# A change to a kernel

A Trainium2 kernel in raw Bass. Each change is traced through the code before it is run; then its result is given, and at the end why.

## The inputs

From the reference program:

~~~python
D_MODEL = 1024
BATCH = 1
SEQ = 1024
DEPTH = 1
GRID_W = 64
CTX_LEN = 256
HEAD_DIM = 64
N_Q_HEADS = 12
N_KV_HEADS = 4
Q_PER_KV = N_Q_HEADS // N_KV_HEADS
ATTN_WIDTH = N_Q_HEADS * HEAD_DIM
KV_WIDTH = N_KV_HEADS * HEAD_DIM
N_FOURIER_GROUPS = 4
FOURIER_GROUP_DIM = 64
FOURIER_WIDTH = N_FOURIER_GROUPS * FOURIER_GROUP_DIM
MIX_WIDTH = FOURIER_WIDTH + ATTN_WIDTH
IN_WIDTH = FOURIER_WIDTH + ATTN_WIDTH + 2 * KV_WIDTH
Q_BLOCK = 128
ROPE_BASE = 10000.0
N_EXPERTS = 16
EC_CAPACITY_FACTOR = 2
D_EXPERT = 2048
N_MOD = 6
NORM_EPS = 1e-6
kernel_name = "hymba_fnet_gqa_ec_moe_dit"
_drawn_inputs = setup_inputs
def setup_inputs(seed: int = 0) -> dict:
    key = jax.random.key(seed)
    ks = jax.random.split(key, 20)
    f32 = jnp.float32
    nrm = lambda k, shp, s: jax.random.normal(k, shp, f32) * s
    return {
        "x": nrm(ks[0], (BATCH, SEQ, D_MODEL), 1.0),
        "c": nrm(ks[1], (BATCH, D_MODEL), 1.0),
        "ctx": nrm(ks[2], (BATCH, CTX_LEN, D_MODEL), 1.0),
        "c_ctx": nrm(ks[3], (D_MODEL,), 1.0),
        "w_mod": nrm(ks[4], (DEPTH, D_MODEL, N_MOD * D_MODEL), 0.5 * D_MODEL ** -0.5),
        "b_mod": nrm(ks[5], (DEPTH, N_MOD * D_MODEL), 0.02),
        "norm_mix_g": 1.0 + nrm(ks[6], (DEPTH, D_MODEL), 0.1),
        "norm_ffn_g": 1.0 + nrm(ks[7], (DEPTH, D_MODEL), 0.1),
        "w_in": nrm(ks[8], (DEPTH, D_MODEL, IN_WIDTH), D_MODEL ** -0.5),
        "w_four": nrm(ks[9], (DEPTH, N_FOURIER_GROUPS, FOURIER_GROUP_DIM, FOURIER_GROUP_DIM), FOURIER_GROUP_DIM ** -0.5),
        "q_norm_g": 1.0 + nrm(ks[10], (DEPTH, HEAD_DIM), 0.1),
        "k_norm_g": 1.0 + nrm(ks[11], (DEPTH, HEAD_DIM), 0.1),
        "w_out": nrm(ks[12], (DEPTH, MIX_WIDTH, D_MODEL), MIX_WIDTH ** -0.5),
        "w_router": nrm(ks[13], (DEPTH, D_MODEL, N_EXPERTS), D_MODEL ** -0.5),
        "w_gate": nrm(ks[14], (DEPTH, N_EXPERTS, D_MODEL, D_EXPERT), D_MODEL ** -0.5),
        "w_up": nrm(ks[15], (DEPTH, N_EXPERTS, D_MODEL, D_EXPERT), D_MODEL ** -0.5),
        "w_down": nrm(ks[16], (DEPTH, N_EXPERTS, D_EXPERT, D_MODEL), D_EXPERT ** -0.5),
        "final_norm_g": 1.0 + nrm(ks[17], (D_MODEL,), 0.1),
    }
def setup_inputs(seed=0):
    import zlib
    import numpy as np
    out = dict(_drawn_inputs(seed))
    spreads = {}
    factors = {'ctx': 8.0,
     'c_ctx': 3.504,
     'b_mod': 4.156,
     'norm_mix_g': 4.409,
     'norm_ffn_g': 3.05,
     'q_norm_g': 8.0,
     'k_norm_g': 8.0}
    for name, (base, spread) in spreads.items():
        noise = np.random.default_rng([zlib.crc32(name.encode()), seed]).standard_normal(out[name].shape)
        drawn = base * np.exp(spread * noise) if base else spread * noise
        out[name] = __import__('jax').numpy.asarray(drawn.astype(out[name].dtype))
    for name, factor in factors.items():
        out[name] = (out[name] * factor).astype(out[name].dtype)
    return out
~~~

## The kernel

This version passes the check below. Parts that the changes do not touch are left out, as marked.

~~~python
from contextlib import ExitStack
import numpy as np
import concourse.bass as bass
from concourse import mybir
P = 128
D = 1024
N = 1024
L = 256
HD = 64
NQ, NKV = 12, 4
REP = NQ // NKV
FG, FD = 4, 64
FW = FG * FD
QW, KW = NQ * HD, NKV * HD
IN = FW + QW + 2 * KW
QK = QW + KW
NH = NQ + NKV
E = 16
# ... lines 19 to 23 left out
KD = D // P
# ... lines 25 to 27 left out
HALF = N // 2
UC = 512
UM = 256
H2 = 32
EH = H2 + E
SCALE = HD ** -0.5 * HD
# ... lines 34 to 38 left out
AX = mybir.AxisListType.X
INPUTS = ["x", "c", "ctx", "c_ctx", "b_mod", "norm_mix_g", "norm_ffn_g", "w_four",
          "q_norm_g", "k_norm_g", "w_out", "w_router", "final_norm_g"]
def constants():
    n, m = np.arange(N // 2)[:, None], np.arange(N // 2)[None, :]
    m = np.concatenate([m[:, 0::2], m[:, 1::2]], 1)
    turn = 2 * np.pi * ((n * m) % N) / N
# ... lines 46 to 50 left out
    scale = 1 / np.sqrt(N * FD)
    two = np.eye(P // FD)
# ... lines 53 to 69 left out
def build(nc, a, out):
# ... lines 71 to 73 left out
    def sem(name):
        return ctx.enter_context(nc.semaphore(name))
    def sb(name, shape, dt=F32, where=ctx):
        return where.enter_context(nc.sbuf_tensor(name, shape, dt))
# ... lines 78 to 81 left out
    w_mod, w_in = a["w_mod"], a["w_in"]
# ... lines 83 to 88 left out
    with ctx:
        psum = ctx.enter_context(nc.psum_tensor("banks", [P, 8, 512], F32))
        ident = sb("ident", [P, P])
        ones = sb("ones", [P, P])
        G1, SH2, SC2, G2 = range(4)
# ... lines 94 to 100 left out
        rows = ctx.enter_context(nc.sbuf_tensor("rows", [P, 4, D], F32, side="right"))
        aff = ctx.enter_context(nc.sbuf_tensor("aff", [E, N], F32, side="right"))
        cand = ctx.enter_context(nc.sbuf_tensor("cand", [EH, N // 2], F32, side="right"))
# ... lines 104 to 110 left out
def nc_phase_a(nc, sem, a, psum, ident, ones, eps_c, ks, vs, f_tok, q_d, mod_d, x_d, ctx_d, w_mod, w_in):
# ... lines 112 to 115 left out
    NCH = IN // UC
    CW = KD * UC
    QUARTER = KD * UM // 4
    RING = 3
# ... lines 120 to 137 left out
    g_qk = at("a_g_qk", [P, 2, HD], F32, small)
# ... lines 139 to 168 left out
    XT, PJ, QT, MB = 0, 2, 5, 7
# ... lines 170 to 177 left out
    with nc.Block() as block:
# ... lines 179 to 274 left out
        def _(act):
# ... lines 276 to 278 left out
            def square(n):
# ... lines 280 to 282 left out
                act.activation(psum[:, XT:XT + 2, :].rearrange("p a n -> p (a n)"), xt[:, :], ACT.Square, accum_out=stat[:, n % 2, 0:1]).then_inc(s["ss_done"], 1)
            def normal(n):
                act.wait_ge(s["rstd_done"], n + 1)
                act.activation(xt[:, :], xt[:, :], ACT.Identity, scale=stat[:, n % 2, 2:3]).then_inc(s["xn_done"], 1)
            def turn(n, half):
                j = 0 if lat(n) else 1
                act.wait_ge(s["xT_done"], 2 * n + half + 1)
                if half == 0:
                    after(act, s["pj2"], n - 1)
                    if n == 0:
                        act.wait_ge(s["cols_done"], 2)
                for k in range(4 * half, 4 * half + 4):
                    i = act.activation(h_f[n % 2][:, k, :], psum[:, XT + half, k % 4 * P:(k % 4 + 1) * P], ACT.Identity,
                                       scale=mod_col[:, 0, j, k:k + 1], bias=mod_col[:, 1, j, k:k + 1])
                i.then_inc(s["hf_done"], 1)
            def high(n):
                act.wait_ge(s["hf_done"], 2 * n + 2)
                act.activation(h_hi[n % 2][:, :, :], h_f[n % 2][:, :, :], ACT.Copy).then_inc(s["hh_done"], 1)
            def weights(c, half):
# ... lines 302 to 308 left out
                act.activation(w_hi[:, c, k, :], w_raw[:, c, k, :], ACT.Copy).then_inc(s["wh_done"], 1)
            def out1(n):
# ... lines 311 to 313 left out
                act.activation(prj[:, 256:768], psum[:, PJ + 1, :], ACT.Copy).then_inc(s["ev1"], 1)
            def out0(n):
                act.wait_ge(s["pj0"], n + 1)
                act.activation(f_tok[:, n, :], psum[:, PJ, 0:FW], ACT.Copy)
                act.activation(prj[:, 0:256], psum[:, PJ, FW:UC], ACT.Copy).then_inc(s["ev0"], 1)
            def out2(n):
# ... lines 320 to 324 left out
                act.activation(vs[:, n, :, 0, :], psum[:, PJ + 2, KW:2 * KW].rearrange("p (h d) -> p h d", d=HD), ACT.Copy).then_inc(s["ev2"], 1)
            def queries(n):
                after(act, s["k_out"], 64 * n)
                after(act, s["q_out"], 32 * min(n, TL))
                for b in range(0 if lat(n) else 1, 2):
                    c0 = 0 if lat(n) or b == 0 else 2 * P
                    act.wait_ge(s["qt_done"], qt_count(n) + (b + 1 if lat(n) else 1))
                    act.activation(qst[:, 4 * b + c0 // P:4 * b + 4, 0, :],
                                   psum[:, QT + b, c0:].rearrange("p (h n) -> p h n", n=P), ACT.Copy).then_inc(s["qhi_done"], 1)
            def row(n):
                act.wait_ge(s["row_mm"], n + 1)
                after(act, s["row_out"], 16 * n)
                act.activation(mrow[:, :], psum[0:1, MB, :], ACT.Copy).then_inc(s["row_ev"], 1)
            def spectra():
                for i in range(2):
                    for c in range(2):
                        act.wait_ge(s["g_mm"], 2 * i + c + 1)
                        act.activation(gt[:, c, i, i:HALF], psum[:, 2 * c + i, i:HALF], ACT.Copy).then_inc(s["gt_done"], 1)
                        if i == 1:
                            act.activation(mid[:, c:c + 1], psum[:, 2 * c + 1, 0:1], ACT.Copy).then_inc(s["mid_done"], 1)
            def mixed():
                for c in range(2):
                    act.wait_ge(s["y_mm"], 3 * c + 1)
                    act.activation(y_t[:, c, 0:HALF].rearrange("p (j b) -> p b j", b=2),
                                   psum[:, 2 * c, :].rearrange("p (b j) -> p b j", b=2), ACT.Copy).then_inc(s["y_done"], 1)
# ... lines 350 to 355 left out
            for i, u in enumerate(ON_PE):
                act.wait_ge(s["unit_used"], i + 1)
                act.activation(c_rows[:, i * UM:(i + 1) * UM], psum[0:2, 2 + i % 2, 0:UM], ACT.Copy).then_inc(s["c_row_done"], 1)
# ... lines 359 to 371 left out
            for n in range(TS + 2):
# ... lines 373 to 384 left out
                if n + 1 < TS:
                    turn(n + 1, 0)
# ... lines 387 to 390 left out
                if n + 1 < TS:
                    turn(n + 1, 1)
# ... lines 393 to 399 left out
        def _(dve):
            order = [0]
            def link(ins):
                order[0] += 1
                ins.then_inc(s["dve_order"], 1)
                dve.wait_ge(s["dve_order"], order[0])
            def hv(ap):
                return ap.rearrange("p (h d) -> p h d", d=HD)
            def weights(c, half):
                dve.wait_ge(s["wh_done"], w_parts(c) + half + 1)
                k = slice(4 * half, 4 * half + 4)
                dve.tensor_tensor(w_lo[:, c, k, :], w_raw[:, c, k, :], w_hi[:, c, k, :].bitcast(F32), ALU.subtract).then_inc(s["wl_done"], 1)
            def low(n):
                dve.wait_ge(s["hh_done"], n + 1)
                dve.tensor_tensor(h_lo[n % 2][:, :, :], h_f[n % 2][:, :, :], h_hi[n % 2][:, :, :].bitcast(F32), ALU.subtract).then_inc(s["hl_done"], 1)
            def values(n):
                dve.wait_ge(s["ev2"], n + 1)
                dve.tensor_tensor(vs[:, n, :, 1, :], hv(psum[:, PJ + 2, KW:2 * KW]), vs[:, n, :, 0, :].bitcast(F32), ALU.subtract).then_inc(s["v_done"], 1)
# ... lines 418 to 423 stand in the diff
                dve.tensor_tensor(hv(qkn[:, QW:QK]), hv(prj[:, QW:QK]),
                                  g_qk[:, 1, :].unsqueeze(1).broadcast_to([P, NKV, HD]), ALU.mult).then_inc(s["g_done"], 1)
            def sums(n):
                c0, h0 = (0, 0) if lat(n) else (QW, NQ)
                dve.wait_ge(s["sq_done"], n + 1)
                dve.tensor_reduce(ss[:, 0, h0:NH], hv(sq[:, c0:QK]), AX, ALU.add).then_inc(s["ss16_done"], 1)
            def rotate(n):
                c0, h0 = (0, 0) if lat(n) else (QW, NQ)
                dve.wait_ge(s["rstd16_done"], n + 1)
                ins = dve.tensor_tensor(hv(qkn[:, c0:QK]), hv(qkn[:, c0:QK]),
                                        ss[:, 0, h0:NH].unsqueeze(2).broadcast_to([P, NH - h0, HD]), ALU.mult)
                if not lat(n):
                    ins.then_inc(s["rope_done"], 1)
                    return
                link(ins)
# ... lines 439 to 443 left out
                for half in range(2):
                    tab = rope[:, 1, t, :].rearrange("p (g s d) -> p g s d", g=2, s=2)[:, :, half, :]
                    ins = dve.tensor_tensor(r5[:, :, :, half, :], q5[:, :, :, 1 - half, :],
                                            tab.unsqueeze(1).broadcast_to([P, NH, 2, HD // 4]), ALU.mult)
                link(ins)
                link(dve.tensor_tensor(hv(qkn[:, :]), hv(qkn[:, :]), rope[:, 0, t, :].unsqueeze(1).broadcast_to([P, NH, HD]), ALU.mult))
                dve.tensor_tensor(qkn[:, :], qkn[:, :], sq[:, :], ALU.add).then_inc(s["rope_done"], 1)
            def queries(n):
                for b in range(0 if lat(n) else 1, 2):
                    c0 = 0 if lat(n) or b == 0 else 2 * P
                    dve.wait_ge(s["qhi_done"], qt_count(n) + (b + 1 if lat(n) else 1))
                    j = slice(4 * b + c0 // P, 4 * b + 4)
# ... lines 456 to 463 left out
            def first_unit(i, u):
                last = [None, None]
                dve.wait_ge(unit_in[u], 16)
                for k in range(KD):
                    for j in range(2):
                        ins = weigh(first_acc[i][:, j, :], slot[u][:, k, :], c_sig[:, k, j:j + 1], last[j], k == 0)
                        if k == KD - 1 and j == 1:
                            ins.then_inc(s["first_used"], 1)
                        else:
                            order[0] += 1
                            ins.then_inc(s["dve_order"], 1)
                            last[j] = (s["dve_order"], order[0])
            last = [None, None]
            def modulation(n, half):
                if half == 0:
                    after(dve, s["row_mm"], n)
                for q in (2 * half, 2 * half + 1):
                    i = 4 * n + q
                    dve.wait_ge(ring_in[i % RING], 16 * (i // RING + 1))
                    for k in range(2):
                        for x in range(2):
                            ins = weigh(acc[:, x, :], ring[i % RING][:, x, k * UM:(k + 1) * UM], c_sig[:, 2 * q + k, 0:1],
                                        None if q == 0 and k == 0 else last[x], q == 0 and k == 0)
                            if k == 1 and x == 1:
                                ins.then_inc(s["mod_used"], 1)
                                last[x] = (s["mod_used"], i + 1)
                            else:
                                order[0] += 1
                                ins.then_inc(s["dve_order"], 1)
# ... lines 493 to 505 left out
            def mixed():
                for c in range(2):
                    dve.wait_ge(s["y_mm"], 3 * c + 2)
                    dve.tensor_copy(y_t[:, c, N - 2:HALF:-2], psum[:, AB[c], 1:HB])
                    dve.tensor_copy(y_t[:, c, N - 1:HALF:-2], psum[:, AB[c], HB:HALF]).then_inc(s["y_done"], 1)
                    dve.wait_ge(s["y_mm"], 3 * c + 3)
                    dve.tensor_copy(y_t[:, c, HALF:HALF + 1], psum[:, 2 * c + 1, 384:385]).then_inc(s["y_done"], 1)
# ... lines 513 to 519 left out
            for j in range(2):
                dve.tensor_tensor(mod_col[:, 1, j, :], cols[:, 0, j, :], bg_col[:, 0:KD], ALU.add)
                link(dve.tensor_tensor(mod_col[:, 0, j, :], cols[:, 1, j, :], bg_col[:, KD:2 * KD], ALU.add))
                dve.scalar_tensor_tensor(out=mod_col[:, 0, j, :], in0=mod_col[:, 0, j, :], scalar=1.0,
                                         in1=g_col, op0=ALU.add, op1=ALU.mult).then_inc(s["cols_done"], 1)
# ... lines 525 to 557 left out
        def _(pe):
            pe.wait_ge(s["ident_done"], 1)
            pe.wait_ge(s["small_in"], 16 * 4)
            pe.transpose(psum[:, 6, 0:5 * KD], vec[:, :], ident[0:5 * KD, 0:5 * KD]).then_inc(s["vec_t"], 1)
            pe.wait_ge(s["silu_done"], 1)
            def turn(n, half):
                pe.wait_ge(s["xn_done"], n + 1)
                after(pe, s["hf_done"], 2 * (n - 1) + half + 1 if n > 0 else 0)
                for k in range(4 * half, 4 * half + 4):
                    i = pe.transpose(psum[:, XT + half, k % 4 * P:(k % 4 + 1) * P], xt[:, k * P:(k + 1) * P], ident[:, :])
                i.then_inc(s["xT_done"], 1)
# ... lines 569 to 591 left out
            def row(n):
# ... lines 593 to 597 left out
                pe.matmul(psum[0:1, MB, :], ones[:, 0:1], acc[:, :, :].rearrange("p a n -> p (a n)"), start=True, stop=True).then_inc(s["row_mm"], 1)
# ... lines 599 to 616 left out
            def mixed():
                pe.wait_ge(s["ab_done"], 2)
                for c in range(2):
# ... lines 620 to 623 left out
                    pe.matmul(psum[:, AB[c], 1:HALF], ab[:, c, 2, :], gt[:, c, 1, 1:HALF], start=False, stop=True).then_inc(s["y_mm"], 1)
# ... lines 625 to 647 left out
            for n in range(TS):
# ... lines 649 to 653 left out
                else:
# ... lines 655 to 657 left out
                    turn(n + 1, 0)
                    project(n, 0)
                    turn(n + 1, 1)
# ... lines 661 to 678 left out
def nc_phase_b(nc, ctx, sem, sb, a, K, psum, ident, ones, rows, aff, cand, eps_c, ks, vs, y_t,
               q_d, mod_d, h2_d, acc_d, x_d):
    G1, SH2, SC2, G2 = range(4)
    B = ExitStack()
    wout = sb("wout", [P, KD, D], F32, B)
    wrt = sb("wrt", [P, KD, E], F32, B)
    qt = sb("qt", [P, NQ, 2, P], F32R, B)
    pr = [sb(f"pr{i}", [P, KEYS], F32, B) for i in range(6)]
    pth = sb("pth", [P, 4, REP * P], F32R, B)
    ptl = sb("ptl", [P, 4, REP * P], F32R, B)
    diag = [sb(f"diag{i}", [P, REP, P], F32, B) for i in range(2)]
    rbc = sb("rbc", [P, REP * P], F32, B)
# ... lines 691 to 698 stand in the diff
    x2 = sb("x2", [P, D], F32, B)
    h2 = sb("h2", [P, D], F32, B)
    junk2 = sb("junk2", [P, D], F32, B)
    h2t = sb("h2t", [P, KD, P], F32, B)
# ... lines 703 to 709 stand in the diff
    q_in = [sem(f"b_q_in{g}") for g in range(NKV)]
    CH = [(0, 512), (512, 1024), (1024, KEYS)]
    NCH = len(CH)
    NS = NCH * NQ
    KT = TS
    NT = KT * NKV
    PTB, OB, MB = 4, 6, 7
    MISC0 = 2
    EARLY, LATE = (0, 1, 2, 6, 7), (3, 4, 5)
    def bank_of(name, cur):
        return MB if cur else {"OP0": 0, "OP1": 1, "HT0": 2, "HT1": 3}[name]
    def misc(t, j):
        return j if isinstance(t, int) and t == 0 else MISC0 + 10 * (t - 1) + j
# ... lines 723 to 728 left out
    def use_numbers(prev, cur):
# ... lines 730 to 738 left out
        if prev:
            names += ["HT1", "RT", "AF"]
# ... lines 741 to 743 left out
    def items(i, prev, cur):
# ... lines 745 to 747 left out
        lo, hi = ((0, 4), (4, 7), (7, 10))[i % 3]
        return [KT * g + k for k in range(lo, hi)]
    def behind(t, i, prev, cur):
        if i == 0:
            return (t - 1, NQ - 1) if prev else None
        return (t, i - 1) if cur else None
    with nc.Block() as block:
        @block.sync
        def _(sp):
            def queries(t):
                for g in range(NKV):
                    if not (isinstance(t, int) and t == 0):
                        sp.wait_ge(s["s_done"], NS * (t - 1) + NCH * REP * (g + 1))
# ... lines 761 to 765 left out
            sp.dma_start(rows[:, :, :].rearrange("p a d -> p (a d)"), mod_d.partition_broadcast(P)).then_inc(s["rows_in"], 16)
            for dst, v in ((h2[:, :], a["b_mod"][0][2 * D:3 * D]), (junk2[:, :], a["b_mod"][0][3 * D:4 * D]), (h2t[:, :, :].rearrange("p k n -> p (k n)"), a["b_mod"][0][4 * D:5 * D]),
                           (xr[:, :], a["b_mod"][0][5 * D:6 * D]), (x2[:, :], a["norm_ffn_g"][0])):
                sp.dma_start(dst, v.partition_broadcast(P)).then_inc(s["rows_in"], 16)
            sp.dma_start(wrt[:, :, :], a["w_router"][0].rearrange("(k p) e -> p k e", p=P)).then_inc(s["w_in"], 16)
            wo = a["w_out"][0]
            for g in range(NKV):
                half = (g % 2) * HD
                sp.dma_start(wout[half:half + HD, 3 * (g // 2):3 * (g // 2) + REP, :],
                             wo[FW + g * REP * HD:FW + (g + 1) * REP * HD, :].rearrange("(r p) n -> p r n", p=HD)).then_inc(s["w_in"], 16)
            sp.dma_start(wout[:, 6:8, :], wo[0:FW, :].rearrange("(k p) n -> p k n", p=P)).then_inc(s["w_in"], 16)
            def step(t, prev, cur):
                if cur and prev:
                    queries(t)
                if prev:
                    if isinstance(t, int) and t == 1:
                        sp.wait_ge(s["rows_done"], 1)
                    after(sp, s["x2_done"], (t - 1) * 2)
# ... lines 784 to 790 stand in the diff
            sp.wait_ge(s["h2_out"], 16 * TL)
        @block.gpsimd
        def _(pool):
            def step(t, prev, cur):
                use = use_numbers(prev, cur)
                fl = flushes(prev, cur)
                if prev:
                    after(pool, s["x2_done"], 2 * (t - 1))
                    pool.tensor_copy(mix[:, 6:8, :], y_t[:, :, bass.ds((t - 1) * P, P)]).then_inc(s["ymix_done"], 1)
                for i in range(NQ):
                    if i in fl:
                        G = 4 * t + fl[i]
                        par, g = fl[i] % 2, fl[i] % 4
                        h = slice(par * HD, (par + 1) * HD)
                        pool.wait_ge(s["osum_done"], G + 1)
                        pool.wait_ge(s["misc_free"], misc(t, use[f"R{i}"]) + 1)
                        pool.tensor_tensor(mix[h, 3 * (g // 2):3 * (g // 2) + REP, :].rearrange("p r n -> p (r n)"),
                                           osum[h, :], rbc[h, :], ALU.mult).then_inc(s["mix_done"], 1)
# ... lines 809 to 815 stand in the diff
                        of_tile = use if i else use_numbers(not (isinstance(t, int) and t == 1), True)
                        if f"R{REP * g}" in of_tile:
                            pool.wait_ge(s["misc_mm"], misc(tb, of_tile[f"R{REP * g}"]) + 1)
                        pool.wait_ge(s["rden_done"], NKV * tb + g + 1)
                        pool.tensor_tensor(diag[g % 2][:, :, :], ident[:, :].unsqueeze(1).broadcast_to([P, REP, P]),
                                           rden[:, REP * g:REP * g + REP].unsqueeze(2).broadcast_to([P, REP, P]), ALU.mult).then_inc(s["diag_done"], 1)
                    if prev and i == 6:
                        pool.wait_ge(s["ss_done"], t)
                        pool.tensor_tensor(st2[:, 1:2], st2[:, 0:1], eps_c[:, 1:2], ALU.add).then_inc(s["mean"], 1)
                        pool.wait_ge(s["mean"], t)
                        pool.tensor_tensor(st2[:, 2:3], st2[:, 1:2], eps_c[:, 0:1], ALU.pow).then_inc(s["rstd_done"], 1)
            pool.memset(cand[:, :], 0.0).then_inc(s["cand_zero"], 1)
            pool.wait_ge(s["rows_in"], 16 * 6)
            for i, tmp in ((G1, h2[:, :]), (SH2, junk2[:, :]), (SC2, h2t[:, :, :].rearrange("p k n -> p (k n)")), (G2, xr[:, :])):
                pool.tensor_tensor(rows[:, i, :], rows[:, i, :], tmp, ALU.add).then_inc(s["bias_done"], 1)
            pool.wait_ge(s["bias_done"], 4)
            pool.tensor_scalar(rows[:, SC2, :], rows[:, SC2, :], 1.0, ROOT, ALU.add, ALU.mult).then_inc(s["scale_done"], 1)
            pool.wait_ge(s["scale_done"], 1)
            pool.tensor_tensor(rows[:, SC2, :], rows[:, SC2, :], x2[:, :], ALU.mult).then_inc(s["rows_done"], 1)
            schedule(step, pool)
        @block.scalar
        def _(act):
            def step(t, prev, cur):
                use = use_numbers(prev, cur)
                fl = flushes(prev, cur)
                for i in range(NQ):
                    its = items(i, prev, cur)
                    ex = behind(t, i, prev, cur)
                    for c in range(NCH + 1):
                        if ex and c < NCH:
# ... lines 846 to 857 stand in the diff
                            after(act, s["osum_done"], G)
                            if fl[i] % 2 == 0:
                                act.activation(oth[0:HD, :], psum[HD:P, OB, 0:REP * P], ACT.Copy).then_inc(s["oth_done"], 1)
                            else:
                                act.activation(oth[HD:P, :], psum[0:HD, OB, 0:REP * P], ACT.Copy).then_inc(s["oth_done"], 1)
                        if c < len(its):
                            k = its[c]
                            n = NT * t + k
                            act.wait_ge(s["t_done"], n + 1)
                            if not (isinstance(t, int) and t == 0 and k < 4):
                                act.wait_ge(s["pv_done"], n - 3)
                            act.activation(pth[:, k % 4, :], psum[:, PTB + k % 2, 0:REP * P], ACT.Copy).then_inc(s["hi_done"], 1)
                        if c == 0 and i in fl:
# ... lines 871 to 883 stand in the diff
                        act.activation(cand[0:E, :], aff[:, 0:HALF], ACT.Copy).then_inc(s["cand_done"], 1)
                        act.activation(cand[H2:EH, 0:HALF - P], aff[:, HALF:N - P], ACT.Copy).then_inc(s["cand_done"], 1)
                    if prev and i == 6:
# ... lines 887 to 909 stand in the diff
                    count[0] += 1
                    ins.then_inc(s["dve_order"], 1)
                    dve.wait_ge(s["dve_order"], base + count[0])
                for i in range(NQ):
                    its = items(i, prev, cur)
                    for c in range(NCH + 1):
# ... lines 916 to 926 stand in the diff
                            dve.tensor_tensor(ptl[:, k % 4, :], psum[:, PTB + k % 2, 0:REP * P], pth[:, k % 4, :].bitcast(F32),
                                              ALU.subtract).then_inc(s["lo_done"], 1)
                        if c == 0 and i in fl:
                            G = 4 * t + fl[i]
                            par = fl[i] % 2
                            h = slice(par * HD, (par + 1) * HD)
# ... lines 933 to 938 stand in the diff
                        hs = slice(REP * g, REP * g + REP)
                        dve.wait_ge(s["exp_done"], NS * tb + NCH * (h + 1))
                        ins = dve.tensor_reduce(den[:, hs, 3], den[:, hs, 0:3], AX, ALU.add)
                        if not (isinstance(tb, int) and tb == 0):
                            dve.wait_ge(s["diag_done"], NKV * (tb - 1) + g + 1)
                        ins.then_inc(s["op_sum"], 1)
                        dve.wait_ge(s["op_sum"], NKV * tb + g + 1)
                        dve.reciprocal(rden[:, hs], den[:, hs, 3]).then_inc(s["rden_done"], 1)
                    if prev and i in (4, 5):
                        j = i - 4
                        c = slice(j * 512, (j + 1) * 512)
                        dve.wait_ge(s["misc_mm"], misc(t, use[f"OP{j}"]) + 1)
# ... lines 951 to 956 left out
                        dve.tensor_tensor(x2[:, c], psum[:, bank_of(f"OP{j}", cur), :], rows[:, G1, c], ALU.mult).then_inc(s["misc_free"], 1)
                        dve.wait_ge(s["misc_free"], misc(t, use[f"OP{j}"]) + 1)
                        dve.tensor_tensor(x2[:, c], x2[:, c], xr[:, c], ALU.add).then_inc(s["x2_done"], 1)
                    if prev and i == 7:
                        dve.wait_ge(s["rstd_done"], t)
                        after(dve, s["h2_out"], 16 * (t - 1))
                        if not cur:
                            for c in (slice(0, 512), slice(512, D)):
                                chain(dve.scalar_tensor_tensor(out=h2[:, c], in0=x2[:, c], scalar=st2[:, 2:3], in1=rows[:, SC2, c],
                                                               op0=ALU.mult, op1=ALU.mult))
                                dve.tensor_tensor(h2[:, c], h2[:, c], rows[:, SH2, c], ALU.add).then_inc(s["h2b"], 1)
# ... lines 968 to 981 stand in the diff
            def step(t, prev, cur):
                use = use_numbers(prev, cur)
                fl = flushes(prev, cur)
                def times(k):
                    n = NT * t + k
                    g, kt = k // KT, k % KT
                    pe.wait_ge(s["lo_done"], n + 1)
                    if kt == 0:
                        after(pe, s["osum_done"], 4 * t + g)
                    v = vs[:, kt, g % 4, :, :].rearrange("p a d -> p (a d)")
                    pe.matmul(psum[:, OB, 0:REP * P], v, pth[:, k % 4, :], start=(kt == 0), stop=False)
                    ins = pe.matmul(psum[:, OB, 0:REP * P], v, ptl[:, k % 4, :], start=False, stop=(kt == KT - 1))
                    ins.then_inc(s["pv_done"], 1)
                def misc_free(name):
                    after(pe, s["misc_free"], misc(t, use[name]))
                def out_part(j, ks_, first, last):
                    for k in ks_:
# ... lines 999 to 1004 stand in the diff
                        if cur and c < NCH:
                            lo, hi = CH[c]
                            n = NCH * i + c
                            if c == 0 and i % REP == 0:
                                pe.wait_ge(q_in[i // REP], 32 * (t + 1))
                            if not (isinstance(t, int) and t == 0 and n < 4):
                                pe.wait_ge(s["exp_done"], NS * t + n - 3)
                            o = psum[:, n % 4, 0:hi - lo]
                            pe.matmul(o, qt[:, i, 0, :], ks[:, i // 3, lo:hi], start=True, stop=False)
                            pe.matmul(o, qt[:, i, 1, :], ks[:, i // 3, lo:hi], start=False, stop=True).then_inc(s["s_done"], 1)
# ... lines 1015 to 1018 left out
                        if c < len(its):
# ... lines 1020 to 1022 left out
                            if kt in (0, 4, 8):
                                pe.wait_ge(s["exp_done"], 9 * (4 * t + g) + 7 + kt // 4)
                            if not (isinstance(t, int) and t == 0 and k < 2):
                                pe.wait_ge(s["lo_done"], n - 1)
                            for r in range(REP):
                                ins = pe.transpose(psum[:, PTB + k % 2, r * P:(r + 1) * P],
                                                   pr[(g % 2) * 3 + r][:, kt * P:(kt + 1) * P], ident[:, :])
                            ins.then_inc(s["t_done"], 1)
                            if kt >= 2:
                                times(k - 2)
                        if prev and cur and i in (4, 5):
                            j = i - 4
                            if c == 0:
                                if isinstance(t, int) and t == 1 and j == 0:
                                    pe.wait_ge(s["w_in"], 16 * 6)
                                pe.wait_ge(s["mix_done"], 4 * t)
                                pe.wait_ge(s["ymix_done"], t)
                                misc_free(f"OP{j}")
                            ins = out_part(j, (2 * c, 2 * c + 1), c == 0, c == NCH)
                            if c == NCH:
                                ins.then_inc(s["misc_mm"], 1)
                        if c == 0 and i in fl:
                            G = 4 * t + fl[i]
                            pe.wait_ge(s["diag_done"], G + 1)
# ... lines 1047 to 1052 stand in the diff
                    if not cur and i in (0, 1):
                        pe.wait_ge(s["exp_done"], NS * TL)
# ... lines 1055 to 1078 stand in the diff
    G1, SH2, SC2, G2 = range(4)
    M = ExitStack()
    CH = KD * UC // 2
    NJ = DE // UC
    NK = UC // P
    w_exp = a["w_exp"]
    raw = [[sb(f"raw{w}{c}", [P, CH], F32, M) for c in range(2)] for w in range(3)]
    NH2 = N // 2
    top = sb("top", [EH, CAP], F32, M)
    topi = sb("topi", [EH, CAP], U32, M)
    topf = sb("topf", [EH, CAP], F32, M)
    rtop, rtopf = (sb(n, [EH, CAP], F32, M) for n in ("rtop", "rtopf"))
# ... lines 1091 to 1096 left out
    xe = sb("xe", [P, D], F32, M)
    x_hi, x_lo = ([sb(f"x_{n}{i}", [P, KD, P], F32R, M) for i in range(2)] for n in ("hi", "lo"))
    w_hi, w_lo = ([[sb(f"w_{n}{i}{c}", [P, CH], F32R, M) for c in range(2)] for i in range(2)] for n in ("hi", "lo"))
    sil = sb("sil", [P, UC], F32, M)
    hid = sb("hid", [P, UC], F32, M)
    h_hi, h_lo = (sb(f"h_{n}", [P, NK, P], F32R, M) for n in ("hi", "lo"))
    d_hi, d_lo = ([sb(f"d_{n}{k}", [P, D], F32R, M) for k in range(NK)] for n in ("hi", "lo"))
    ysc = sb("ysc", [P, D], F32, M)
    sqj = psum[:, 0:2, :].rearrange("p a n -> p (a n)")
    carry = sb("carry", [P, 2], F32, M)
    fgain = sb("fgain", [P, D], F32, M)
    xa = [raw[t // 4][t // 2 % 2][:, t % 2 * D:(t % 2 + 1) * D] for t in range(TL)]
    LAST = TL
    fst = sb("fst", [P, TL + 1, 3], F32, M)
    s = {n: sem("m_" + n) for n in (
        "top_order", "merged", "carried", "top_done", "top_t", "cols_done", "idx_g", "x_in", "x_mm", "x_a", "x_b",
        "gate_mm", "up_mm", "sil_done", "hid_done", "ht_mm", "ht_done", "down_mm", "y_done", "y_out", "sel_done",
        "hi_done", "lo_done", "d_hi_done", "d_lo_done", "h_lo_done", "fg_in", "a_done", "mean", "rstd", "norm_done", "last_sum", "last_out")}
# ... lines 1115 to 1128 left out
    with nc.Block() as block:
        @block.sync
        def _(sp):
# ... lines 1132 to 1151 left out
            for t in range(TL):
                if t % 2 == 0:
                    sp.wait_ge(s["lo_done"], 4 * (NJ * E - 1) + t // 2 + 1)
# ... lines 1155 to 1159 left out
        def _(pool):
            pool.wait_ge(s["cols_done"], 2)
            pool.memset(carry[:, :], 0.0).then_inc(s["carried"], 1)
            def carrier(n):
                pool.wait_ge(s["carried"], n + 1)
                pool.tensor_tensor(carry[:, 1:2], carry[:, 0:1], carry[:, 0:1], ALU.add).then_inc(s["carried"], 1)
            def gather(e):
                if isinstance(e, int) and e == 0:
                    pool.indirect_dma_start(out=xe[:, :], out_offset=None, in_=h2_d,
                                            in_offset=bass.IndirectOffsetOnAxis(ap=icol[:, 0:1], axis=0)).then_inc(s["x_in"], 16)
                    return
                pool.wait_ge(s["x_in"], 16 * e)
                pool.tensor_copy(idx_g[:, :], icol[:, bass.ds(e, 1)]).then_inc(s["idx_g"], 1)
# ... lines 1173 to 1175 left out
                pool.indirect_dma_start(out=xe[:, :], out_offset=None, in_=h2_d,
                                        in_offset=bass.IndirectOffsetOnAxis(ap=idx_g[:, 0:1], axis=0)).then_inc(s["x_in"], 16)
            def scatter(e):
                after(pool, s["y_out"], 16 * e)
                pool.tensor_copy(idx_s[:, :], icol[:, bass.ds(e, 1)])
                pool.tensor_copy(gate_s[:, :], gcol[:, bass.ds(e, 1)]).then_inc(s["sel_done"], 1)
# ... lines 1182 to 1184 left out
                pool.indirect_dma_start(out=acc_d, out_offset=bass.IndirectOffsetOnAxis(ap=idx_s[:, 0:1], axis=0),
                                        in_=ysc[:, :], in_offset=None, compute_op=ALU.add).then_inc(s["y_out"], 16)
# ... lines 1187 to 1200 left out
            pool.indirect_dma_start(out=xe[:, :], out_offset=None, in_=acc_d,
                                    in_offset=bass.IndirectOffsetOnAxis(ap=idx_s[:, 0:1], axis=0)).then_inc(s["x_in"], 16)
            for t in range(TL + 1):
                pool.wait_ge(s["a_done"], t + 1)
                pool.tensor_tensor(fst[:, t, 1:2], fst[:, t, 0:1], eps_c[:, 1:2], ALU.add).then_inc(s["mean"], 1)
# ... lines 1206 to 1214 left out
        def _(act):
# ... lines 1216 to 1230 left out
            def turn(e, j):
                st = NJ * e + j
                act.wait_ge(s["ht_mm"], st + 1)
                after(act, s["down_mm"], NK * st)
                act.activation(h_hi[:, :, :].rearrange("p k n -> p (k n)"), psum[:, HB, :], ACT.Copy).then_inc(s["ht_done"], 1)
# ... lines 1236 to 1270 left out
        def _(dve):
# ... lines 1272 to 1309 left out
            def turn(e, j):
                st = NJ * e + j
                dve.wait_ge(s["ht_done"], st + 1)
                dve.tensor_tensor(h_lo[:, :, :].rearrange("p k n -> p (k n)"), psum[:, HB, :],
                                  h_hi[:, :, :].bitcast(F32).rearrange("p k n -> p (k n)"), ALU.subtract).then_inc(s["h_lo_done"], 1)
# ... lines 1315 to 1370 left out
        def _(pe):
# ... lines 1372 to 1384 left out
            def project(e, par, j, which):
# ... lines 1386 to 1395 left out
                for k in range(KD):
                    if k % 4 == 0:
                        pe.wait_ge(s["lo_done"], 4 * st + 2 * which + k // 4 + 1)
                    hi, lo = (w[which][k // 4][:, (k % 4) * UC:(k % 4 + 1) * UC] for w in (w_hi, w_lo))
# ... lines 1400 to 1404 left out
            def turn(e, j):
                st = NJ * e + j
                pe.wait_ge(s["hid_done"], st + 1)
                after(pe, s["h_lo_done"], st)
                if isinstance(e, int) and e == 0 and j == 0:
                    pe.wait_ge(s["x_b"], 2)
                for k in range(NK):
                    i = pe.transpose(psum[:, HB, k * P:(k + 1) * P], hid[:, k * P:(k + 1) * P], ident[:, :])
                i.then_inc(s["ht_mm"], 1)
# ... lines 1414 to 1456 left out
~~~

## The check

Each version is built for the chip and then run in the instruction-level simulator with its race detector on. The run must end, and the outputs must be finite and agree with the reference within bounds. A version can fail by a data race, a semaphore race, a deadlock, NaN or inf, wrong values, a read of memory that it has not written, or a refusal by the build. The simulator fills memory that was never written with NaN and refuses most reads of bytes that still belong to an earlier tile.

## Change 1, to the kernel above

~~~diff
--- before.py
+++ after.py
@@ -418,6 +418,7 @@
             def scaled(n):
                 if n == 0:
                     dve.wait_ge(s["kv_tab"], 32)
+                    link(dve.tensor_scalar(g_qk[:, 1, :], g_qk[:, 1, :], -SCALE, None, ALU.mult))
                 after(dve, s["qt_done"], qt_count(n))
                 if lat(n):
                     dve.tensor_tensor(hv(qkn[:, 0:QW]), hv(prj[:, 0:QW]), g_qk[:, 0, :].unsqueeze(1).broadcast_to([P, NQ, HD]), ALU.mult)
@@ -691,8 +692,7 @@
     oth = sb("oth", [P, REP * P], F32, B)
     osum = sb("osum", [P, REP * P], F32, B)
     mix = sb("mix", [P, KD, P], F32, B)
-    mx = sb("mx", [P, NQ, 4], F32, B)
-    nb = sb("nb", [P, NQ], F32, B)
+    mn = sb("mn", [P, NQ, 4], F32, B)
     den = sb("den", [P, NQ, 4], F32, B)
     rden = sb("rden", [P, NQ], F32, B)
     xr = sb("xr", [P, D], F32, B)
@@ -703,7 +703,7 @@
     st2 = sb("st2", [P, 4], F32, B)
     lg = sb("lg", [P, 4, E], F32, B)
     s = {n: sem("b_" + n) for n in (
-        "w_in", "s_done", "nb_done", "exp_done", "t_done", "hi_done", "lo_done", "pv_done", "osum_done",
+        "w_in", "s_done", "mn_done", "exp_done", "t_done", "hi_done", "lo_done", "pv_done", "osum_done",
         "rden_done", "diag_done", "misc_mm", "misc_free", "oth_done", "mix_done", "ymix_done", "x_in",
         "x2_done", "ss_done", "rstd_done", "mean", "h2a", "h2b", "h2_out", "x2_out", "neg_done", "lexp",
         "dve_order", "op_sum", "rows_in", "bias_done", "scale_done", "rows_done", "cand_zero", "cand_done")}
@@ -784,7 +784,7 @@
                     sp.dma_start(xr[:, :], x_d[t - 1]).then_inc(s["x_in"], 16)
                     sp.wait_ge(s["x2_done"], t * 2)
                     sp.dma_start(acc_d.rearrange("(t p) d -> t p d", p=P)[t - 1], x2[:, :]).then_inc(s["x2_out"], 16)
-                    sp.wait_ge(s["h2b"], t if cur else t + 1)
+                    sp.wait_ge(s["h2b"], 2 * t)
                     sp.dma_start(h2_d.rearrange("(t p) d -> t p d", p=P)[t - 1], h2[:, :]).then_inc(s["h2_out"], 16)
             schedule(step, sp)
             sp.wait_ge(s["x2_out"], 16 * TL)
@@ -809,7 +809,9 @@
                         pool.wait_ge(s["mix_done"], G + 1)
                     if prev and cur and i == 8:
                         pool.wait_ge(s["h2a"], t)
-                        pool.tensor_tensor(h2[:, :], h2[:, :], rows[:, SH2, :], ALU.add).then_inc(s["h2b"], 1)
+                        for c in (slice(0, 512), slice(512, D)):
+                            pool.tensor_tensor(h2[:, c], h2[:, c], rows[:, SH2, c], ALU.add).then_inc(s["h2b"], 1)
+                        pool.wait_ge(s["h2b"], 2 * t)
                     if i % REP == 0 and behind(t, i, prev, cur):
                         tb, h = behind(t, i, prev, cur)
                         g = h // REP
@@ -846,12 +848,12 @@
                             tb, h = ex
                             lo, hi = CH[c]
                             if c == 0:
-                                act.wait_ge(s["nb_done"], NQ * tb + h + 1)
+                                act.wait_ge(s["mn_done"], NQ * tb + h + 1)
                                 g = h // 3
                                 if not (isinstance(tb, int) and tb == 0 and g < 2):
                                     act.wait_ge(s["t_done"], KT * (4 * tb + g - 1))
                             act.activation(pr[(h // 3 % 2) * 3 + h % 3][:, lo:hi], psum[:, (NCH * h + c) % 4, 0:hi - lo], ACT.Exp,
-                                           bias=nb[:, h:h + 1], scale=SCALE, accum_out=den[:, h, c:c + 1]).then_inc(s["exp_done"], 1)
+                                           bias=mn[:, h, 3:4], scale=-1.0, accum_out=den[:, h, c:c + 1]).then_inc(s["exp_done"], 1)
                         if c == 0 and i in fl:
                             G = 4 * t + fl[i]
                             act.wait_ge(s["pv_done"], KT * (G + 1))
@@ -871,13 +873,23 @@
                             act.wait_ge(s["misc_mm"], misc(t, use[f"R{i}"]) + 1)
                             after(act, s["mix_done"], G)
                             act.activation(rbc[:, :], psum[:, MB, 0:REP * P], ACT.Copy).then_inc(s["misc_free"], 1)
+                        if prev and (i, c) == (9, 3):
+                            act.wait_ge(s["misc_mm"], misc(t, use["HT1"]) + 1)
+                            act.activation(h2t[:, 4:8, :].rearrange("p k n -> p (k n)"), psum[:, bank_of("HT1", cur), :], ACT.Copy).then_inc(s["misc_free"], 1)
+                        if prev and (i, c) == (10, 2):
+                            act.wait_ge(s["neg_done"], t)
+                            act.activation(lg[:, 1, :], psum[:, MB, 0:E], ACT.Exp, bias=st2[:, 3:4], scale=1.0,
+                                           accum_out=lg[:, 2, 0:1]).then_inc(s["lexp"], 1)
+                        if prev and (i, c) == (11, 2):
+                            act.wait_ge(s["misc_mm"], misc(t, use["AF"]) + 1)
+                            if cur:
+                                act.activation(aff[:, bass.ds((t - 1) * P, P)], psum[0:E, MB, 0:P], ACT.Copy).then_inc(s["misc_free"], 1)
+                            else:
+                                act.activation(cand[H2:EH, HALF - P:HALF], psum[0:E, MB, 0:P], ACT.Copy).then_inc(s["misc_free"], 1)
                     if prev and i == 8:
                         act.wait_ge(s["misc_mm"], misc(t, use["HT0"]) + 1)
                         after(act, s["neg_done"], t - 1)
                         act.activation(h2t[:, 0:4, :].rearrange("p k n -> p (k n)"), psum[:, bank_of("HT0", cur), :], ACT.Copy).then_inc(s["misc_free"], 1)
-                    if prev and i == 9:
-                        act.wait_ge(s["misc_mm"], misc(t, use["HT1"]) + 1)
-                        act.activation(h2t[:, 4:8, :].rearrange("p k n -> p (k n)"), psum[:, bank_of("HT1", cur), :], ACT.Copy).then_inc(s["misc_free"], 1)
                     if not cur and i == 4:
                         act.wait_ge(s["cand_zero"], 1)
                         act.wait_ge(s["misc_free"], misc(t, 0))
@@ -887,23 +899,13 @@
                         act.wait_ge(s["x2_done"], 2 * t)
                         after(act, s["rstd_done"], t - 1)
                         act.activation(junk2[:, :], x2[:, :], ACT.Square, accum_out=st2[:, 0:1]).then_inc(s["ss_done"], 1)
-                    if prev and i == 10:
-                        act.wait_ge(s["neg_done"], t)
-                        act.activation(lg[:, 1, :], psum[:, MB, 0:E], ACT.Exp, bias=st2[:, 3:4], scale=1.0,
-                                       accum_out=lg[:, 2, 0:1]).then_inc(s["lexp"], 1)
-                    if prev and i == 11:
-                        act.wait_ge(s["misc_mm"], misc(t, use["AF"]) + 1)
-                        if cur:
-                            act.activation(aff[:, bass.ds((t - 1) * P, P)], psum[0:E, MB, 0:P], ACT.Copy).then_inc(s["misc_free"], 1)
-                        else:
-                            act.activation(cand[H2:EH, HALF - P:HALF], psum[0:E, MB, 0:P], ACT.Copy).then_inc(s["misc_free"], 1)
             schedule(step, act)
         @block.vector
         def _(dve):
             def step(t, prev, cur):
                 use = use_numbers(prev, cur)
                 fl = flushes(prev, cur)
-                PER0, PER = 2 * NQ, 2 * NQ + 2
+                PER0, PER = NQ, NQ + 2
                 base = 0 if isinstance(t, int) and t == 0 else PER0 + (t - 1) * PER
                 count = [0]
                 def chain(ins):
@@ -916,11 +918,10 @@
                         if cur and c < NCH:
                             lo, hi = CH[c]
                             dve.wait_ge(s["s_done"], NS * t + NCH * i + c + 1)
-                            ins = dve.tensor_reduce(mx[:, i, c:c + 1], psum[:, (NCH * i + c) % 4, 0:hi - lo], AX, ALU.max)
+                            ins = dve.tensor_reduce(mn[:, i, c:c + 1], psum[:, (NCH * i + c) % 4, 0:hi - lo], AX, ALU.min)
                         if cur and c == NCH - 1:
                             chain(ins)
-                            chain(dve.tensor_reduce(mx[:, i, 3:4], mx[:, i, 0:3], AX, ALU.max))
-                            dve.tensor_scalar(nb[:, i:i + 1], mx[:, i, 3:4], -SCALE, None, ALU.mult).then_inc(s["nb_done"], 1)
+                            dve.tensor_reduce(mn[:, i, 3:4], mn[:, i, 0:3], AX, ALU.min).then_inc(s["mn_done"], 1)
                         if c < len(its):
                             k = its[c]
                             dve.wait_ge(s["hi_done"], NT * t + k + 1)
@@ -933,6 +934,14 @@
                             dve.wait_ge(s["oth_done"], G + 1)
                             after(dve, s["mix_done"], G)
                             dve.tensor_tensor(osum[h, :], psum[h, OB, 0:REP * P], oth[h, :], ALU.add).then_inc(s["osum_done"], 1)
+                        if prev and (i, c) == (10, 1):
+                            dve.wait_ge(s["misc_mm"], misc(t, use["RT"]) + 1)
+                            chain(dve.tensor_reduce(lg[:, 2, 1:2], psum[:, MB, 0:E], AX, ALU.max))
+                            dve.tensor_scalar(st2[:, 3:4], lg[:, 2, 1:2], -1.0, None, ALU.mult).then_inc(s["neg_done"], 1)
+                        if prev and (i, c) == (11, 0):
+                            dve.wait_ge(s["lexp"], t)
+                            chain(dve.reciprocal(lg[:, 2, 2:3], lg[:, 2, 0:1]))
+                            dve.tensor_scalar(lg[:, 0, :], lg[:, 1, :], lg[:, 2, 2:3], None, ALU.mult).then_inc(s["misc_free"], 1)
                     if i % REP == 0 and behind(t, i, prev, cur):
                         tb, h = behind(t, i, prev, cur)
                         g = h // REP
@@ -968,14 +977,6 @@
                             continue
                         dve.scalar_tensor_tensor(out=h2[:, :], in0=x2[:, :], scalar=st2[:, 2:3], in1=rows[:, SC2, :],
                                                  op0=ALU.mult, op1=ALU.mult).then_inc(s["h2a"], 1)
-                    if prev and i == 10:
-                        dve.wait_ge(s["misc_mm"], misc(t, use["RT"]) + 1)
-                        chain(dve.tensor_reduce(lg[:, 2, 1:2], psum[:, MB, 0:E], AX, ALU.max))
-                        dve.tensor_scalar(st2[:, 3:4], lg[:, 2, 1:2], -1.0, None, ALU.mult).then_inc(s["neg_done"], 1)
-                    if prev and i == 11:
-                        dve.wait_ge(s["lexp"], t)
-                        chain(dve.reciprocal(lg[:, 2, 2:3], lg[:, 2, 0:1]))
-                        dve.tensor_scalar(lg[:, 0, :], lg[:, 1, :], lg[:, 2, 2:3], None, ALU.mult).then_inc(s["misc_free"], 1)
             schedule(step, dve)
         @block.tensor
         def _(pe):
@@ -999,6 +1000,20 @@
                         ins = pe.matmul(psum[:, bank_of(f"OP{j}", cur), :], mix[:, k, :], wout[:, k, j * 512:(j + 1) * 512],
                                         start=(first and k == ks_[0]), stop=(last and k == ks_[-1]))
                     return ins
+                def turn(j):
+                    pe.wait_ge(s["h2b"], 2 * (t - 1) + 1 + j)
+                    if cur:
+                        misc_free(f"HT{j}")
+                    for k in range(4):
+                        ins = pe.transpose(psum[:, bank_of(f"HT{j}", cur), k * P:(k + 1) * P], h2[:, (4 * j + k) * P:(4 * j + k + 1) * P], ident[:, :])
+                    ins.then_inc(s["misc_mm"], 1)
+                def route():
+                    misc_free("RT" if cur else "HT1")
+                    for k in range(KD):
+                        if not cur and k == KD // 2:
+                            misc_free("RT")
+                        ins = pe.matmul(psum[:, MB, 0:E], h2t[:, k, :], wrt[:, k, :], start=(k == 0), stop=(k == KD - 1))
+                    ins.then_inc(s["misc_mm"], 1)
                 for i in range(NQ):
                     its = items(i, prev, cur)
                     for c in range(NCH + 1):
@@ -1047,6 +1062,13 @@
                             misc_free(f"R{i}")
                             pe.matmul(psum[:, MB, 0:REP * P], ones[:, :], diag[fl[i] % 2][:, :, :].rearrange("p r n -> p (r n)"),
                                       start=True, stop=True).then_inc(s["misc_mm"], 1)
+                        if prev and (i, c) in ((8, 3), (9, 2)):
+                            turn(i - 8)
+                        if prev and (i, c) == (10, 0):
+                            route()
+                        if prev and (i, c) == (11, 1):
+                            misc_free("AF")
+                            pe.transpose(psum[0:E, MB, 0:P], lg[:, 0, :], ident[:, :]).then_inc(s["misc_mm"], 1)
                     if not cur and i in (4, 5):
                         pe.wait_ge(s["mix_done"], 4 * t)
                         out_part(i - 4, LATE, False, True).then_inc(s["misc_mm"], 1)
@@ -1055,24 +1077,6 @@
                         pe.wait_ge(s["mix_done"], 4 * t - 2)
                         pe.wait_ge(s["ymix_done"], t)
                         out_part(i, EARLY, True, False)
-                    if prev and i in (8, 9):
-                        j = i - 8
-                        pe.wait_ge(s["h2b"], t if cur else t + j)
-                        if cur:
-                            misc_free(f"HT{j}")
-                        for k in range(4):
-                            ins = pe.transpose(psum[:, bank_of(f"HT{j}", cur), k * P:(k + 1) * P], h2[:, (4 * j + k) * P:(4 * j + k + 1) * P], ident[:, :])
-                        ins.then_inc(s["misc_mm"], 1)
-                    if prev and i == 10:
-                        misc_free("RT" if cur else "HT1")
-                        for k in range(KD):
-                            if not cur and k == KD // 2:
-                                misc_free("RT")
-                            ins = pe.matmul(psum[:, MB, 0:E], h2t[:, k, :], wrt[:, k, :], start=(k == 0), stop=(k == KD - 1))
-                        ins.then_inc(s["misc_mm"], 1)
-                    if prev and i == 11:
-                        misc_free("AF")
-                        pe.transpose(psum[0:E, MB, 0:P], lg[:, 0, :], ident[:, :]).then_inc(s["misc_mm"], 1)
             schedule(step, pe)
     B.close()
 def nc_phase_m(nc, ctx, sem, sb, a, psum, ident, rows, cand, eps_c, h2_d, acc_d, out_d, out_rows, unit_in):
~~~

### Trace

1. The diff, hunk by hunk.
 - Phase A `scaled`: `g_qk[:, 1, :]` is multiplied in place by `-SCALE`, on `dve_order`.
 - SBUF: `mx` and `nb` give way to `mn` [P, 12, 4]; space shrinks.
 - Semaphore `nb_done` becomes `mn_done`.
 - SP: the `h2b` wait is now `2 * t`.
 - Pool, i == 8: the `h2` add is two halves with two `h2b` increments and a wait.
 - ACT: the exp takes bias `mn[:, h, 3:4]` and scale -1.0. HT1, router exp and AF copies move to (9,3), (10,2), (11,2).
 - DVE: `PER0, PER` become NQ, NQ+2. Max becomes min, and one chained op is gone. The router ops move to (10,1) and (11,0).
 - PE: `turn` at (8,3) and (9,2), `route` at (10,0), AF transpose at (11,1).

2. Is the algebra right? `SCALE = HD ** -0.5 * HD` = 8. The key gain times -8 makes each score s' = -8s. `mn[:, h, 3]` is min(s') = -max(8s). The exp gives exp(-s' + mn) = exp(8s - max 8s), which is what the old `bias=nb`, `scale=SCALE` gave. A factor of -8 changes only sign and exponent, so the rounding of `ks` to F32R is unaffected. The normaliser multiplies `qkn` by `ss` after the gain. Who produces `sq` is left out; the old gain was already arbitrary per element, so sums that followed the gain would not have been an RMS norm.

3. Is the in-place gain ordered? `dve.wait_ge(s["kv_tab"], 32)` stands before it, the wait that guarded the old reads of `g_qk`. The new op is inside `if n == 0`, so it runs once. `link` increments `dve_order` and waits for `order[0]`, so the later multiply by `g_qk[:, 1, :]` reads the finished value. The Trainium skill's VectorE page warns that a same-engine read after write needs a semaphore; this one has it. Later `(s["dve_order"], order[0])` pairs come from the running counter and shift with it.

4. DVE counts in phase B. Each head now has one `chain(ins)` at c == 2, so tile 0 makes 12 increments = PER0. A step with both prev and cur adds two router chains: 14 = PER. Bases are 0, 12, 26, and for t = 8, 12 + 7*14 = 110. The drain step adds h2 chains, but nothing follows it. Moving the router blocks inside the c loop keeps the running count in program order. The constants agree.

5. Can `mn` be overwritten under ACT's read? Tile t+1, head i, chunk c waits `s_done` 36(t+1)+3i+c+1. PE issued that matmul after `exp_done` of 36(t+1)+3i+c-3 or more. Head i of tile t ends at 36t+3i+3, far below. The slot-3 write is later still. Read after write: the exp waits `mn_done` 12tb+h+1, incremented by the reduce that writes slot 3. Slots 0 to 2 are written before `chain(ins)` waits, and the reduce reads them after it. The operand is a [P,1] fp32 SBUF slice, legal as a bias.

6. `h2b` totals. In steps 1 to 7 Pool adds 2 each, giving 14. In step 8 the DVE loop over two slices adds 2, giving 16. SP waits 2t: 2, 14, 16. PE waits 2(t-1)+1+j: at t = 1 values 1 and 2, at t = 8 values 15 and 16. Could value 1 be met by the second half? The GPSIMD page says each core starts N+1 only after its share of N, so N+1 cannot complete on all eight before N. Are Pool's and DVE's increments ordered? DVE at t = 8 waits `h2_out` 112, whose DMA followed SP's wait for 14. The halves are disjoint columns: `turn(0)` reads 0:512 and `turn(1)` reads 512:1024.

7. Is `h2` rewritten under a transpose? DVE writes `h2` at step t, i == 7. It has earlier waited `misc_mm` of RT in step t-1, and PE issues RT after both turns. MATMULs complete in program order by the TensorE page, so this closes.

8. Order of the shared MB uses. `R{i}` sits at 0, 3, 6, 9 (the body of `flushes` is left out; `f"R{REP * g}"` and the `mix_done` waits of `4 * t` imply this). Old PE order: R0, R3, OP0, OP1, R6, HT0, R9, HT1, RT, AF, ten per tile as `misc` says. New: HT0 at (8,3), R9 at (9,0), HT1 at (9,2), RT at (10,0), AF at (11,1). R9 precedes HT1 still, so the numbering holds.

9. Does a cycle appear in i = 8 to 9? PE (8,3) needs Pool's i == 8 halves, which need `h2a` from the end of DVE i = 7, and R6 freed at ACT (6,0). ACT copies HT0 after its i = 8 loop. PE (9,0) needs `exp_done` 36t+25, from ACT (9,0), which is reached after that copy. ACT frees R9 in (9,0), after `mix_done` 4t+1 from Pool i = 6. PE (9,2) then runs `turn(1)`, needing that and Pool's second half (`h2b` 2t). ACT (9,3) needs the transposes of PE (9,3), then the HT1 result, both already issued without it.

10. i = 10 and 11. PE `route` at (10,0) waits for HT1 freed by ACT (9,3); that needs PE up to (9,3) only. DVE (10,1) needs score n = 31, which needs `exp_done` 36t+28 from ACT (10,0), and `hi_done` from ACT (10,1). It then posts `neg_done`. ACT (10,2) does its exp and its `pth` copy before waiting for `neg_done`, so DVE (10,2) is fed. DVE (11,0) needs ACT's copy at (11,0), reachable after `lexp`; it then frees RT. PE (11,1) needs that and score n = 34, with `exp_done` 36t+31 from ACT (11,0). ACT (11,2) needs the transpose of PE (11,2) and AF. Every edge points backwards.

11. The drain step, t = 8. The c loops run on all three engines whether or not cur holds. `turn` uses banks 2 and 3, free after PE's wait for `exp_done` NS*TL. `route` waits for HT0 freed (`misc_free("HT1")`) and at k = 4 for HT1 freed, from ACT i = 8 and (9,3). The DVE `continue` is at i == 7 and skips no moved block.

12. Bank 7 and router buffers. PE writes RT, DVE reads after `misc_mm`, ACT reads after `neg_done`, and DVE frees after `lexp`; PE writes AF only after `misc_free`. ACT and DVE never read MB together. `lg[:, 0, :]` is rewritten in the next tile behind that tile's RT, after the previous AF. `h2t` is rewritten after `neg_done` t-1, behind the route that read it.

13. Weighing. No count, bank or order was found broken. The riskiest new access is PE reading half of `h2` after a single Pool increment, closed by `pe.wait_ge(s["h2b"], 2 * (t - 1) + 1 + j)` with in-order Pool shares. Some risk stays in left-out lines such as the producer of `sq`. The forecast is a pass.

Verdict before the run: it passes the check (chance of passing: 87 in 100).

### Result

The version passed the check. It also gave the right result on a Trainium2 chip.

## Why change 1 passed

A near version failed with a data race:

~~~text
RaceCondition: Serialization hazard (Pool instruction with Q7 core 4 reading SBUF partitions 64-79 then Pool instruction with Q7 core 0 reading SBUF partitions 64-79): the earlier instruction is Pool instruction #85 and engine Pool is only synchronized with Pool instructions through #84 when the current instruction issues; two Q7 cores both reading, or both writing, the same 16 SBUF partitions at the same time can corrupt data and hang the Pool engine (seen on trn2 hardware). Make the Pool engine wait for the earlier instruction's completion before it issues the current one.
Earlier instruction:
[cut]
~~~

From that version to this one:

~~~diff
--- before.py
+++ after.py
@@ -812,4 +812,5 @@
                         for c in (slice(0, 512), slice(512, D)):
                             pool.tensor_tensor(h2[:, c], h2[:, c], rows[:, SH2, c], ALU.add).then_inc(s["h2b"], 1)
+                        pool.wait_ge(s["h2b"], 2 * t)
                     if i % REP == 0 and behind(t, i, prev, cur):
                         tb, h = behind(t, i, prev, cur)
~~~

The easiest place to break was Pool's split `h2` add. Each half starts at partition 0, so core 4 reads partitions 64-79. The next flush, at i == 9, multiplies `osum[h, :]` by `rbc[h, :]`. With `par` 1 it starts at partition 64, so core 0 reads 64-79 (`flushes` is left out, but the `mix_done` waits put par 1 there).

The near version lacks only `pool.wait_ge(s["h2b"], 2 * t)` after the halves. Its message names that core pattern: core 4, then core 0, with Pool synchronized only through #84. The names are cut, so it is likely that #85 is the second half. The first half is covered indirectly: PE's `turn(0)` at (8,3) waits for it before the R9 matmul, and Pool waits for R9's `misc_free`. `turn(1)`, which waits for the second half, comes at (9,2), after R9. The added wait covers both halves.

In the kernel before the change, one full add was covered the same way, since PE waited for `h2b` `t` at i == 8, before R9.

The GPSIMD page agrees that consecutive Pool instructions are no barrier between cores.

The trace in hindsight. The forecast was right. The closure of semaphore counts and queue positions, steps 4 to 12, carried it, and the counts recompute: `h2b` 2 to 16, bases 12, 26 and 110, `h2_out` 112. The cross-core risk was missed, though: step 1 listed the Pool wait, and step 6 tested the counts and SP's and PE's use of `h2b`, not Pool's. Step 13 named PE's use as the riskiest access, while the near run points to Pool's own next instruction. Steps 8 to 10 lean on the left-out `flushes` and on the left-out lines of `items` and the transposes, and step 2 guesses about `sq`. The pass on simulator and chip settles step 2's doubt about the values, and the simulator found no cycle.

To carry over. When a full-width Pool instruction is split or its consumers move, check the next Pool instruction with another start partition: every part needs a completion wait that reaches Pool before it, direct or through other engines.
